# A change to a kernel

A Trainium2 kernel in raw Bass. Each change is traced through the code before it is run; then its result is given, and at the end why.

## The inputs

From the reference program:

~~~python
D_MODEL = 1024
BATCH = 1
SEQ = 256
DEPTH = 2
D_MIX = D_MODEL
POOL_WIDTH = D_MIX // 4
POOL_WINDOWS = (2, 4, 8, 16)
POOL_GROUP = POOL_WIDTH // len(POOL_WINDOWS)
QK_NOPE = 128
QK_ROPE = 64
V_HEAD = 128
ATTN_WIDTH = D_MIX - POOL_WIDTH
N_HEADS = ATTN_WIDTH // V_HEAD
Q_LORA = 384
KV_LORA = 256
IN_WIDTH = POOL_WIDTH + Q_LORA + KV_LORA + QK_ROPE
ROPE_THETA = 10000.0
Q_BLOCK = 128
N_EXPERTS = 64
TOP_K = 8
N_GROUPS = 8
TOPK_GROUPS = 4
D_EXPERT = D_MODEL // 4
ROUTED_SCALE = 2.5
DISPATCH_BLOCK = 256
DEEPNORM_ALPHA = (2.0 * DEPTH) ** 0.25
DEEPNORM_BETA = (8.0 * DEPTH) ** -0.25
LN_EPS = 1e-5
RMS_EPS = 1e-6
kernel_name = "hybrid_pool_mla_moe_deepnorm_adaln"
_drawn_inputs = setup_inputs
def setup_inputs(seed: int = 0) -> dict:
    key = jax.random.key(seed)
    ks = jax.random.split(key, 26)
    L, D, E, F = DEPTH, D_MODEL, N_EXPERTS, D_EXPERT
    def nrm(k, shape, scale):
        return jax.random.normal(k, shape, jnp.float32) * scale
    return {
        "x": nrm(ks[0], (BATCH, SEQ, D), 1.0),
        "c": nrm(ks[1], (BATCH, D), 1.0),
        "positions": (jnp.arange(SEQ, dtype=jnp.int32)[None, :]
                      + jax.random.randint(ks[2], (BATCH, 1), 0, 4096, dtype=jnp.int32)),
        "w_ada": nrm(ks[3], (L, D, 6 * D), D ** -0.5),
        "b_ada": nrm(ks[4], (L, 6 * D), 0.01),
        "w_in": nrm(ks[5], (L, D, IN_WIDTH), D ** -0.5),
        "q_norm_g": 1.0 + nrm(ks[6], (L, Q_LORA), 0.01),
        "kv_norm_g": 1.0 + nrm(ks[7], (L, KV_LORA), 0.01),
        "w_uq": nrm(ks[8], (L, Q_LORA, N_HEADS * (QK_NOPE + QK_ROPE)), Q_LORA ** -0.5),
        "w_ukv": nrm(ks[9], (L, KV_LORA, N_HEADS * (QK_NOPE + V_HEAD)), KV_LORA ** -0.5),
        "w_pool": nrm(ks[10], (L, len(POOL_WINDOWS), POOL_GROUP, POOL_GROUP), POOL_GROUP ** -0.5),
        "pool_scale": 1.0 + nrm(ks[11], (L, POOL_WIDTH), 0.1),
        "w_out": nrm(ks[12], (L, D_MIX, D), DEEPNORM_BETA * D_MIX ** -0.5),
        "ln1_g": 1.0 + nrm(ks[13], (L, D), 0.01),
        "ln1_b": nrm(ks[14], (L, D), 0.01),
        "w_router": nrm(ks[15], (L, D, E), D ** -0.5),
        "router_bias": nrm(ks[16], (L, E), 0.01),
        "w_exp_gate": nrm(ks[17], (L, E, D, F), D ** -0.5),
        "w_exp_up": nrm(ks[18], (L, E, D, F), D ** -0.5),
        "w_exp_down": nrm(ks[19], (L, E, F, D), DEEPNORM_BETA * F ** -0.5),
        "w_sh_gate": nrm(ks[20], (L, D, F), D ** -0.5),
        "w_sh_up": nrm(ks[21], (L, D, F), D ** -0.5),
        "w_sh_down": nrm(ks[22], (L, F, D), DEEPNORM_BETA * F ** -0.5),
        "ln2_g": 1.0 + nrm(ks[23], (L, D), 0.01),
        "ln2_b": nrm(ks[24], (L, D), 0.01),
    }
def setup_inputs(seed=0):
    import zlib
    import numpy as np
    out = dict(_drawn_inputs(seed))
    spreads = {}
    factors = {'q_norm_g': 7.072, 'kv_norm_g': 4.11}
    for name, (base, spread) in spreads.items():
        noise = np.random.default_rng([zlib.crc32(name.encode()), seed]).standard_normal(out[name].shape)
        drawn = base * np.exp(spread * noise) if base else spread * noise
        out[name] = __import__('jax').numpy.asarray(drawn.astype(out[name].dtype))
    for name, factor in factors.items():
        out[name] = (out[name] * factor).astype(out[name].dtype)
    return out
~~~

## The kernel

This version passes the check below. Parts that the changes do not touch are left out, as marked.

~~~python
from contextlib import ExitStack
import numpy as np
import concourse.bass as bass
from concourse import mybir
P = 128
F32 = mybir.dt.float32
F32R = mybir.dt.float32r
I32 = mybir.dt.int32
ALU = mybir.AluOpType
ACT = mybir.ActivationFunctionType
AX_X = mybir.AxisListType.X
NT = 2
T = NT * P
D = 1024
KT = D // P
# ... lines 16 to 19 left out
QL, KVL, ROPE, NOPE, VH = 384, 256, 64, 128, 128
# ... lines 21 to 25 left out
E, NG, TOPG, TOPK = 64, 8, 4, 8
F = 256
FT = F // P
# ... lines 29 to 45 left out
ADA_W = 2048
# ... lines 47 to 49 left out
CHUNKS = 4
CHUNK_W = 2 * D // CHUNKS
# ... lines 52 to 59 left out
C_ID = 0
C_MASK = C_ID + P
C_UP = C_MASK + 3 * P
C_ONE = C_UP + P
# ... lines 64 to 116 left out
def decoder_trunk(nc, x, c, positions, w_ada, b_ada, w_in, q_norm_g, kv_norm_g, w_uq, w_ukv, w_pool,
# ... lines 118 to 121 left out
    with ExitStack() as ctx:
# ... lines 123 to 141 left out
        modl = sb("modl", 2 * KT)
# ... lines 143 to 146 left out
        acc0 = sb("acc0", ADA_W)
# ... lines 148 to 151 left out
        xT3 = xT.rearrange("p (k t) -> p k t", k=KT)
# ... lines 153 to 159 left out
        router3 = router_sb[:, :].rearrange("p (k e) -> p k e", k=KT)
        ident = const[:, C_ID:C_ID + P]
# ... lines 162 to 164 left out
        ones = const[:, C_ONE:C_ONE + P]
        freq = const[:, C_FREQ:C_FREQ + HALF]
        one_of_32 = const[:, C_SEL:C_SEL + 1]
        one_of_4 = const[:, C_SEL4:C_SEL4 + 4]
        g2_col, b2_col = colk[:, 0:KT], colk[:, KT:2 * KT]
# ... lines 170 to 173 left out
        def gate_w(s):
            return part_w(s, 0, KT * F).rearrange("p (k f) -> p k f", k=KT)
        def up_w(s):
            return part_w(s, KT * F, KT * F).rearrange("p (k f) -> p k f", k=KT)
# ... lines 178 to 185 left out
        mod_bias = [None, sc_row[:, 0:512], sh_row[:, 0:512]]
# ... lines 187 to 219 left out
        S = scat[:, T + 2 * D:].rearrange("p (j n) -> p j n", j=NT)
# ... lines 221 to 234 left out
        shmid = acc0[:, 3 * 512:4 * 512].rearrange("p (k t) -> p k t", k=FT)
        rbias = moe(E)
        assert mt[0] <= W2_W, mt
        shsil = temp[:, 1536:2048]
        def rt(i, n=NT * E):
            return temp[:, i:i + n]
        score = rt(0).rearrange("p (j e) -> p j e", j=NT)
# ... lines 242 to 284 left out
        gb16 = temp[0:2 * KT, P:2 * P]
# ... lines 286 to 288 left out
        ps = ctx.enter_context(nc.psum_tensor("ps", [P, 8, 512], F32))
        acc3 = ps[:, 0:4, :].rearrange("p (j h) n -> p j h n", j=NT)
        MOD_BANK = (None, 6, 7)
        LAT_BANK = (4, 5, 7)
        X2_BANK = ((4, 5), (5, 7))
# ... lines 294 to 311 stand in the diff
        p0_landed = [sem(f"p0_landed{i}") for i in range(CHUNKS * 2)]
        win_landed = [sem(f"win_landed{i}") for i in range(CHUNKS)]
        gu_landed = [[sem(f"gu_landed{half}_{i}") for i in range(SLOTS // 2)] for half in range(2)]
        down_landed = [sem(f"down_landed{i}") for i in range(SLOTS // 2)]
        def passed(eng):
            eng.sem_inc(s["waits_passed"], 1)
        def btab_value(eng, r):
            return eng.value_load(btab[0:1, ds(r, 1)], min_val=B0, max_val=MAXB)
        def blocks(eng, r):
            begin = btab_value(eng, r)
            return begin, btab_value(eng, r + 1)
        def placed(eng, place):
            return eng.value_load(otab[0:1, ds(place, 1)], min_val=0, max_val=E - 1)
        block = ctx.enter_context(nc.Block())
        def start_counts(eng, counts="", twice="", ones=()):
            for n in counts.split():
                eng.sem_inc(s[n], B0)
            for n in twice.split():
                eng.sem_inc(s[n], 2 * B0)
            for one in ones:
                eng.sem_inc(one, 1)
# ... lines 333 to 341 stand in the diff
                for kt in kts:
                    n = ADA_JOBS[l][part] + kt
                    sp.wait_ge(ada_used[n % ADA_BUFS], n // ADA_BUFS + 1)
                    src = w_ada[ds(l, 1), kt * P:(kt + 1) * P, part * ADA_W:(part + 1) * ADA_W]
                    sp.dma_start(ada[n % ADA_BUFS], src.rearrange("a p (g n) -> p (a g) n", g=4)).then_inc(ada_landed[n % ADA_BUFS], 16)
            def next_tiles(kts):
                for kt in kts:
                    n = NEXT_JOB + kt
                    sp.wait_ge(ada_used[n % ADA_BUFS], n // ADA_BUFS + 1)
# ... lines 351 to 360 stand in the diff
                sp.dma_start(dst, mod_val[part][0:P:32, :]).then_inc(s["mod_written"], 16)
            def lay(w, l):
                return w[ds(l, 1)]
            def load_gate_up(l, half, slots, experts):
                dst, w = ((gate_w, w_exp_gate), (up_w, w_exp_up))[half]
                for slot, e in zip(slots, experts):
                    src = w[ds(l, 1), ds(e, 1)].rearrange("a b (p k) f -> p (a b k) f", k=KT)
                    sp.dma_start(dst(slot), src).then_inc(gu_landed[half][slot // 2], 16)
# ... lines 369 to 371 left out
            def row(dst, src, sm_):
                sp.dma_start(dst, src.to_broadcast([P, D])).then_inc(sm_, 16)
            def load_w_in(l, first, end, piece):
                src = lay(w_in, l).rearrange("a (k p) n -> p (a k) n", p=P)
                sp.dma_start(win3[:, first:end, :], src[:, first:end, :]).then_inc(win_landed[piece], 16)
# ... lines 377 to 392 left out
            for l in range(L):
                def mod_row(dst, m, sm_):
                    row(dst, mod_dram[ds(l, 1), m * D:(m + 1) * D], sm_)
                if l == 0:
                    for ck in range(CHUNKS):
                        for half in range(2):
                            kts = slice(half * KT // 2, (half + 1) * KT // 2)
                            for h in range(2):
                                first = h * D + ck * CHUNK_W // 2
                                src = w_ada[0:1, :, first:first + CHUNK_W // 2].rearrange("a (k p) n -> p (a k) n", p=P)
# ... lines 403 to 413 left out
                else:
# ... lines 415 to 418 left out
                    sp.wait_ge(s["gath_done"], (used + 1) * 2)
# ... lines 420 to 422 left out
                    sp.wait_ge(s["layer_ready"], 1)
# ... lines 424 to 426 left out
                    sp.dma_start(band_sb, band_dram).then_inc(s["band_in"], 16)
# ... lines 428 to 430 left out
                    ada_tiles(1, 1, (0, 1, 2, 3))
                sp.wait_ge(s["proj_done"], (l + 1) * NT)
                if l:
                    sp.wait_ge(s["x2_ready"], NT)
# ... lines 435 to 441 stand in the diff
                row(lnb_row, lay(ln1_b, l), s["rows1_in"])
                for dst, src in ((g1_col, lay(ln1_g, l)), (b1_col, lay(ln1_b, l))):
# ... lines 444 to 451 stand in the diff
                    sp.wait_ge(s["acc0_zeroed"], 2)
                    sp.dma_start(acc0[0:1, :], b_ada[1:2, 0:ADA_W]).then_inc(s["acc0_bias_in"], 16)
                    next_tiles((0, 1, 2, 3))
# ... lines 455 to 458 left out
                sp.wait_ge(s["mod_written"], (l + 1) * 32)
                mod_row(g_row, 2, s["rows1_in"])
                for dst, m in ((sc2_col, 4), (sh2_col, 3)):
                    sp.dma_start(dst, mod_dram[ds(l, 1), m * D:(m + 1) * D].rearrange("a (p k) -> p (a k)", k=KT)).then_inc(s["cols_in"], 16)
                if l == 0:
                    next_tiles((5, 6, 7))
                sp.wait_ge(s["pv_ready"], (l + 1) * H)
                sp.dma_start(gate_w(3), lay(w_sh_gate, l).rearrange("a (p k) f -> p (a k) f", k=KT)).then_inc(s["sh_landed"], 16)
                sp.dma_start(up_w(3), lay(w_sh_up, l).rearrange("a (p k) f -> p (a k) f", k=KT)).then_inc(s["sh_landed"], 16)
                sp.dma_start(down_w(3), lay(w_sh_down, l).rearrange("a (k p) d -> p (a k) d", p=P)).then_inc(s["sh_landed"], 16)
                if l == 0:
                    for n in range(NEXT_JOB + 4, NEXT_JOB + 7):
                        sp.wait_ge(ada_used[n % ADA_BUFS], n // ADA_BUFS + 2)
# ... lines 472 to 479 stand in the diff
                        load_gate_up(l, half, (2,), (2,))
                    load_down(l, (2,), (2,))
                sp.wait_ge(s["x1_ready"], l + 1)
                mod_row(g_row, 5, s["rows2_in"])
                row(lng_row, lay(ln2_g, l), s["rows2_in"])
                row(lnb_row, lay(ln2_b, l), s["rows2_in"])
                sp.wait_ge(s["otab_ready"], l + 1)
                passed(sp)
                if l == 0:
# ... lines 489 to 491 left out
                    sp.wait_ge(s["sh_up_done"], l + 1)
# ... lines 493 to 542 left out
            for j in range(NT):
                for half in range(2):
                    q = slice(half * 512, (half + 1) * 512)
                    sp.wait_ge(s["x2_ready"], (L - 1) * NT + 2 * j + half + 1)
                    sp.dma_start(out[0, j * P:(j + 1) * P, q], x3[:, j, q]).then_inc(s["out_done"], 16)
            sp.wait_ge(s["out_done"], 2 * NT * 16)
        @block.tensor
        def _(pe):
            mm = nc.tensor.matmul
            tr = nc.tensor.transpose
# ... lines 553 to 562 stand in the diff
                    mm(ps[:, bank, 0:width], ident, steady[:, 0:width], start=True, stop=True)
            def modulation(l, part, kts):
                for kt in kts:
                    n = ADA_JOBS[l][part] + kt
                    pe.wait_ge(ada_landed[n % ADA_BUFS], (n // ADA_BUFS + 1) * 16)
                    passed(pe)
                    for g in range(4):
                        last = mm(ps[32 * g:32 * g + 32, MOD_BANK[part], :], c32v[:, kt, :], ada[n % ADA_BUFS][:, g, :],
                                  start=kt == 0, stop=kt == KT - 1)
                    last.then_inc(ada_used[n % ADA_BUFS], 1)
            def project_in(kt, j, first, end):
# ... lines 574 to 576 left out
                if end:
                    last.then_inc(s["proj_done"], 1)
            loads = [0] * (SLOTS // 2)
            for l in range(L):
# ... lines 581 to 748 left out
                def mix(j, half):
# ... lines 750 to 752 left out
                    last.then_inc(s["mix_done"], 1)
                def turn_normed(j):
                    pe.wait_ge(s["t_ready"], l * NT + j + 1)
                    tv = t3[:, j, :].rearrange("p (q k) -> p k q", k=KT)
                    for kt in range(KT):
                        tr(ps[:, 4 + kt // 2, (kt % 2) * T + j * P:(kt % 2) * T + (j + 1) * P],
                           tv[:, kt, :], ident).then_inc(s["h2T_done"], 1)
                mix(0, 0)
                mix(0, 1)
                pe.wait_ge(s["mod_val_ready"], (l + 1) * 2)
                mix(1, 0)
                turn_normed(0)
# ... lines 765 to 775 stand in the diff
                        last = mm(ps[:, bank, f * T:(f + 1) * T], w[:, kt, f * P:(f + 1) * P], xT3[:, kt, :],
                                  start=kt == 0, stop=kt == KT - 1)
                    return last
                pe.wait_ge(s["h2A_ready"], (l + 1) * KT)
                pe.wait_ge(s["router_in"], (l + 1) * 16)
                pe.wait_ge(s["sh_landed"], (l + 1) * 48)
                for kt in range(KT):
                    pe.wait_ge(s["h2D_ready"], l * KT + kt + 1)
                    for j in range(NT):
                        last = mm(ps[:, j, 0:E], xT3[:, kt, j * P:(j + 1) * P], router3[:, kt, :],
                                  start=kt == 0, stop=kt == KT - 1)
                    if kt == KT - 1:
# ... lines 788 to 793 stand in the diff
                        for k in range(4):
                            last = tr(ps[:, 4 + 2 * j + half, k * P:(k + 1) * P],
                                      xT3[:, 4 * half + k, j * P:(j + 1) * P], ident)
                        last.then_inc(s["back_done"], 1)
                pe.wait_ge(s["sel_ready"], l + 1)
                mm(ps[:, 0, 0:E], upper, sel[:, 0, :], start=True, stop=True)
                mm(ps[:, 0, E:2 * E], ones, sel[:, 0, :], start=True, stop=False)
                mm(ps[:, 0, E:2 * E], upper, sel[:, 1, :], start=False, stop=True)
                for j in range(NT):
                    mm(ps[0:E, 0, 2 * E:3 * E], ones[:, 0:E], sel[:, j, :], start=j == 0, stop=j == 1)
# ... lines 804 to 809 stand in the diff
                mm(ps[0:1, 0, 4 * E:5 * E], ecol[0:E, 2:3], place[0:E, :], start=True, stop=True)
                mm(ps[0:1, 0, 5 * E:6 * E], const[0:E, C_NUM:C_NUM + 1], place[0:E, :], start=True, stop=True).then_inc(s["order_done"], 1)
                shared(up_w(3), 3, 1, range(4, KT)).then_inc(s["sh_up_done"], 1)
                def gather(half):
                    q = slice(half * 512, (half + 1) * 512)
                    for j in range(NT):
                        for part in (hx_hi, hx_lo):
                            last = mm(ps[:, B_0 + half, :], S[:, j, :], part[:, j, q],
                                      start=j == 0 and part is hx_hi, stop=j == NT - 1 and part is hx_lo)
                    last.then_inc(s["gath_done"], 1)
                def turn_gathered(b, half):
                    pe.wait_ge(s["G_ready"], (b + l) * 2 + half + 1)
# ... lines 822 to 825 left out
                    last.then_inc(s["gT_done"], 1)
                def turned(b):
                    for j in range(NT):
                        last = mm(ps[:, B_T, j * TW:(j + 1) * TW], S[:, j, :], turn_by[j], start=True, stop=True)
                    last.then_inc(s["ST_done"], 1)
                b0 = B0 if l == 0 else total
                pe.wait_ge(s["S_ready"], b0 + 2 * l + 1)
                pe.wait_ge(s["hx_ready"], (l + 1) * 4)
# ... lines 834 to 836 left out
                pe.wait_ge(s["shmid_ready"], l + 1)
                passed(pe)
                for j in reversed(range(NT)):
                    if j == 0:
                        pe.wait_ge(s["G_ready"], (b0 + l + 1) * 2)
                        passed(pe)
                        turn_gathered(b0, 0)
                        turn_gathered(b0, 1)
# ... lines 845 to 850 stand in the diff
                        for half in range(2):
                            last = mm(acc3[:, j, half, :], shmid[:, f, j * P:(j + 1) * P],
                                      down_w(3)[:, f, half * 512:(half + 1) * 512], start=f == 0, stop=f == FT - 1)
                last.then_inc(s["sh_free"], 1)
                pe.wait_ge(s["table_ready"], l + 2)
# ... lines 856 to 925 left out
        def _(act):
            fn = nc.scalar.activation
# ... lines 928 to 939 left out
            for l in range(L):
                if l == 0:
                    table_for(ACT.Sqrt)
                    for kt in range(KT):
                        act.wait_ge(s["xT_done"], kt // 2 + 1)
                        act.wait_ge(s["modl_ready"], kt // 2 + 1)
                        fn(xT3[:, kt, :], ps[:, 4 + kt // 2 % 2, (kt % 2) * T:(kt % 2 + 1) * T], ACT.Identity,
                           scale=modl[:, KT + kt:KT + kt + 1], bias=modl[:, kt:kt + 1]).then_inc(s["xT_ready"], 1)
                else:
                    table_for(ACT.Sqrt)
                    for j in range(NT):
# ... lines 951 to 953 left out
                        for i, kt in enumerate(WIN_ORDER):
                            if i in (0, 3):
                                act.wait_ge(s["xT_done"], CHUNKS + 2 * j + (1 if i == 0 else 2))
                            fn(xT3[:, kt, j * P:(j + 1) * P], ps[:, X2_BANK[j][kt // 4], (kt % 4) * P:(kt % 4 + 1) * P], ACT.Identity,
                               scale=modl[:, KT + kt:KT + kt + 1], bias=modl[:, kt:kt + 1]).then_inc(s["xT_ready"], 1)
# ... lines 959 to 974 left out
                for k in range(5):
                    act.wait_ge(s["lat_done"], l * 3 + k // 2 + 1)
                    fn(latT3[:, k, :], ps[:, LAT_BANK[k // 2], (k % 2) * T:(k % 2 + 1) * T], ACT.Copy,
                       scale=colv[:, k:k + 1]).then_inc(s["latT_ready"], 1)
                act.wait_ge(s["krT_done"], l + 1)
                fn(krT3, ps[:, 0, :].rearrange("p (v t) -> p v t", v=2), ACT.Copy).then_inc(s["krT_ready"], 1)
                for n in range(2, 12):
                    act.wait_ge(s["jobs_done"], l * 12 + n + 1)
                    b = ps[:, JOB_BANK[n % 5], :]
                    if n < 5:
                        dst, src = qT3[:, 2 * (n - 2):2 * (n - 2) + 2, :], b.rearrange("p (h t) -> p h t", h=2)
                    elif n < 8:
                        dst, src = kT3[:, 2 * (n - 5):2 * (n - 5) + 2, :], b.rearrange("p (h t) -> p h t", h=2)
                    else:
                        j, hh = divmod(n - 8, 2)
                        dst, src = v3[:, j, hh * 3 * VH:(hh + 1) * 3 * VH], b[:, 0:3 * VH]
# ... lines 991 to 1002 left out
                for h in range(H):
# ... lines 1004 to 1006 left out
                    if h >= 2:
                        act.wait_ge(s["pv_done"], l * H + h - 1)
                    fn(PT[:, h % 2, :], ps[:, h, 0:3 * P], ACT.Copy).then_inc(s["PT_ready"], 1)
# ... lines 1010 to 1012 left out
                def norm(j):
                    table_for(ACT.Sqrt)
                    act.wait_ge(s["ln_stats"], l * 2 * NT + j + 1)
                    fn(std[:, j:j + 1], mv[:, j, 1:2], ACT.Sqrt, bias=eps_ln).then_inc(s["ln_std"], 1)
                norm(0)
                act.wait_ge(s["mix_done"], l * 4 + 2)
                for kt in range(KT):
                    act.wait_ge(s["h2T_done"], l * NT * KT + (kt | 1) + 1)
                    fn(xT3[:, kt, 0:P], ps[:, 4 + kt // 2, (kt % 2) * T:(kt % 2) * T + P], ACT.Identity,
                       scale=gain_col[:, kt:kt + 1], bias=offset_col[:, kt:kt + 1]).then_inc(s["h2A_ready"], 1)
                norm(1)
                table_for(ACT.Exp)
                act.wait_ge(s["x1_ready"], l + 1)
                act.wait_ge(s["logits_done"], l + 1)
                fn(score, ps[:, 0:2, 0:E], ACT.Exp, scale=-1.0).then_inc(s["esc_ready"], 1)
                table_for(ACT.Silu)
                act.wait_ge(s["sh_gate_done"], l + 1)
                fn(shsil, ps[:, 2, :], ACT.Silu).then_inc(s["shsil_ready"], 1)
                for n in range(4):
                    j, half = divmod(n, 2)
                    act.wait_ge(s["back_done"], l * 4 + n + 1)
                    fn(hx_hi[:, j, half * 512:(half + 1) * 512], ps[:, 4 + n, :], ACT.Copy).then_inc(s["hi_copied"], 1)
                def gathered(b, half):
                    act.wait_ge(s["gath_done"], (b + l) * 2 + half + 1)
                    passed(act)
                    fn(G_sb[:, half * 512:(half + 1) * 512], ps[:, B_0 + half, :], ACT.Copy).then_inc(s["G_ready"], 1)
                def gathered_T(b, half):
                    act.wait_ge(s["gT_done"], (b + l) * 2 + half + 1)
                    passed(act)
                    fn(hTb[:, 4 * half:4 * half + 4, :], ps[:, B_1 - half, :].rearrange("p (k n) -> p k n", k=4), ACT.Copy).then_inc(s["hT_ready"], 1)
# ... lines 1043 to 1047 left out
                act.wait_ge(s["table_ready"], l + 2)
# ... lines 1049 to 1063 left out
                for j in range(NT):
# ... lines 1065 to 1071 left out
                    fn(std[:, j:j + 1], ssd[:, j:j + 1], ACT.Sqrt, scale=1.0 / D, bias=eps_ln).then_inc(s["std2_ready"], 1)
        @block.gpsimd
        def _(pool):
            eng = nc.gpsimd
            start_counts(pool, "S_ready rc_ready dist_ready")
            eng.memset(acc0[:, :], 0.0).then_inc(s["acc0_zeroed"], 1)
            eng.memset(eps_ln, LN_EPS)
            eng.memset(eps_rms, RMS_EPS).then_inc(s["eps_set"], 1)
            pool.wait_ge(s["consts_in"], 16)
            eng.tensor_copy(idg[:, 8:8 + P], ident).then_inc(s["ident_ready"], 1)
            for l in range(L):
                def one_hot(count, n):
                    shape = [P, NT, n, P // n]
                    iota = const[:, C_IOTA:C_IOTA + P // n].unsqueeze(1).unsqueeze(1).to_broadcast(shape)
                    eng.tensor_tensor(S.rearrange("p j (g n) -> p j g n", g=n), iota,
                                      Rc[:, :, 0:n].unsqueeze(3).to_broadcast(shape), ALU.subtract).then_inc(s["dist_ready"], 1)
# ... lines 1088 to 1093 stand in the diff
                first = B0 if l == 0 else last
                pool.wait_ge(s["R_ready"], l + 1)
                passed(pool)
                eng.tensor_copy(Rc[:, :, 0:2], R[:, :, 0:2]).then_inc(s["first_link"], 1)
                pool.wait_ge(s["first_link"], l + 1)
                passed(pool)
                one_hot(first + 2 * l + 1, 2).then_inc(s["S_ready"], 1)
                pool.wait_ge(s["gates_split"], 2 * l + 2)
# ... lines 1102 to 1105 left out
                last.then_inc(s["gates_ready"], 1)
                pool.wait_ge(s["ST_done"], first + l + 1)
                passed(pool)
                pool.wait_ge(s["table_ready"], l + 2)
# ... lines 1110 to 1128 left out
                        eng.tensor_scalar(Rc[:, :, 0:n], Rc[:, :, 0:n], -float(width * QUAD_UNIT), None, ALU.add).then_inc(s["rc_ready"], 1)
# ... lines 1130 to 1139 left out
        def _(dve):
# ... lines 1141 to 1148 left out
            v.tensor_copy(btab[0:1, NROUNDS:NROUNDS + 1], ubase).then_inc(s["table_ready"], 1)
            dve.wait_ge(s["pos_in"], 16)
            dve.wait_ge(s["consts_in"], 16)
# ... lines 1152 to 1155 left out
            def reduce_angle(dst, quarter):
# ... lines 1157 to 1159 left out
                src = ang
                for part in TWO_PI_PARTS:
                    plink(v.scalar_tensor_tensor(dst, turns, -part, src, ALU.mult, ALU.add))
                    src = dst
                if quarter:
                    plink(v.tensor_scalar(dst, dst, 1.5707963267948966, None, ALU.add))
# ... lines 1166 to 1172 stand in the diff
                    links[1] += 1
                    ins.then_inc(s["dve_link"], 1)
                    dve.wait_ge(s["dve_link"], links[1])
                    if own:
                        passed(dve)
                def mod_value(part, plus_one):
                    n = ADA_JOBS[l][part] + KT - 1
                    if part == 1:
# ... lines 1181 to 1187 stand in the diff
                    link(first)
                    return v.tensor_scalar(mod_val[part][plus_one, :], mod_val[part][plus_one, :], 1.0, None, ALU.add)
                def gate_part(kts):
# ... lines 1191 to 1211 left out
                    v.tensor_copy(proj3[:, 1, :].rearrange("p (b n) -> p b n", b=2), ps[:, 2:4, 0:HW]).then_inc(s["projD_ready"], 1)
# ... lines 1213 to 1218 left out
                if l == 0:
                    dve.wait_ge(s["c32_ready"], 1)
                    dve.wait_ge(s["acc0_bias_in"], 32)
                    for c in range(CHUNKS):
                        part = acc0[:, c * CHUNK_W:(c + 1) * CHUNK_W]
# ... lines 1224 to 1253 left out
                v.tensor_copy(krp[:, :, 1, ROPE:P], krp[:, :, 0, 0:ROPE]).then_inc(s["krp_ready"], 1)
                dve.wait_ge(s["tm_done"], l + 1)
                v.tensor_copy(tmT3, ps[:, 1, :].rearrange("p (g t) -> p g t", g=2)).then_inc(s["tm_ready"], 1)
# ... lines 1257 to 1273 left out
                    v.tensor_tensor(rtmp[:, j], q1, si, ALU.mult).then_inc(s["jobsD_ready"], 1)
                    dve.wait_ge(s["jobsD_ready"], l * NT + j + 1)
                    v.tensor_tensor(o2, o2, rtmp[:, j], ALU.add).then_inc(s["qr_ready"], 1)
# ... lines 1277 to 1285 left out
                    v.tensor_scalar(nmx[:, h, :], mx[:, h, :], -SCALE, None, ALU.mult).then_inc(s["s_ready"], 1)
# ... lines 1287 to 1293 left out
                    v.tensor_scalar(sP[:, h % 2, P:3 * P], sP[:, h % 2, P:3 * P], rsm[:, h, 1:2], None, ALU.mult).then_inc(s["probs_ready"], 1)
# ... lines 1295 to 1320 left out
                dve.wait_ge(s["rows1_in"], (l + 1) * 48)
                norm_stats(0, s["mix_done"])
                normalise(0, l * 2 * NT + 1).then_inc(s["t_ready"], 1)
                if l == 0:
                    next_part((5, 6, 7))
                    dve.sem_inc(s["p0_done"], 1)
                norm_stats(1, s["mix_done"])
                normalise(1, l * 2 * NT + 2).then_inc(s["t_ready"], 1)
                dve.wait_ge(s["mix_done"], (l + 1) * 4)
                for kt in range(KT):
                    dve.wait_ge(s["h2T_done"], (l * NT + 1) * KT + (kt | 1) + 1)
                    v.tensor_scalar(xT3[:, kt, P:T], ps[:, 4 + kt // 2, (kt % 2) * T + P:(kt % 2 + 1) * T],
                                    gain_col[:, kt:kt + 1], offset_col[:, kt:kt + 1], ALU.mult, ALU.add).then_inc(s["h2D_ready"], 1)
# ... lines 1334 to 1339 stand in the diff
                link(v.reciprocal(score, score))
                link(v.tensor_tensor(choice, score, rbias.unsqueeze(1).to_broadcast([P, NT, E]), ALU.add), own=True)
                ch = choice.rearrange("p j (g n) -> p (j g) n", g=NG)
# ... lines 1343 to 1347 left out
                other = gs.unsqueeze(2).to_broadcast([P, NT, NG, NG])
# ... lines 1349 to 1360 left out
                keep = grank.rearrange("p j g -> p (j g)").unsqueeze(2).to_broadcast([P, NT * NG, 8])
                drop = gs.rearrange("p j g -> p (j g)").unsqueeze(2).to_broadcast([P, NT * NG, 8])
# ... lines 1363 to 1366 left out
                link(ins, own=True)
                for j in range(NT):
                    ins = v.match_replace(sel[:, j, :], top8[:, j, :], masked[:, j, :], -3e38)
# ... lines 1370 to 1381 stand in the diff
                v.tensor_scalar(R, R, -1024.0, None, ALU.add).then_inc(s["R_ready"], 1)
                v.tensor_copy(ecol[0:E, 2:3], ps[0:E, 0, 3 * E:3 * E + 1])
                v.scalar_tensor_tensor(ecol[0:E, 0:1], ps[0:E, 0, 3 * E:3 * E + 1], float(E), const[0:E, C_KEYC + l:C_KEYC + l + 1], ALU.mult, ALU.add)
# ... lines 1385 to 1387 left out
                v.tensor_scalar(place[0:E, :], const[0:E, C_ORDER + l * E:C_ORDER + (l + 1) * E], ecol[0:E, 1:2], None, ALU.is_equal).then_inc(s["place_ready"], 1)
                for n in range(4):
                    if n == 1:
                        dve.wait_ge(s["order_done"], l + 1)
                        v.tensor_copy(otab[0:1, :], ps[0:1, 0, 5 * E:6 * E]).then_inc(s["otab_ready"], 1)
                        v.tensor_tensor(kweighted, ps[0:1, 0, 4 * E:5 * E], const[0:1, C_WEIGHT:C_WEIGHT + E],
                                        ALU.mult).then_inc(s["order_read"], 1)
                    j, half = divmod(n, 2)
                    q = slice(half * 512, (half + 1) * 512)
                    dve.wait_ge(s["hi_copied"], l * 4 + n + 1)
                    v.tensor_tensor(hx_lo[:, j, q], ps[:, 4 + n, :], hx_hi[:, j, q].bitcast(F32), ALU.subtract).then_inc(s["hx_ready"], 1)
# ... lines 1399 to 1404 stand in the diff
                                     const[0:1, C_STEP:C_STEP + steps].unsqueeze(1).to_broadcast([1, E, steps]), ALU.is_gt))
                link(v.tensor_reduce(kcnt, kabove, AX_X, ALU.add))
                v.tensor_reduce(kmax[:, 0:HEAD], kcnt[:, 0:2 * HEAD].rearrange("p (r n) -> p r n", n=2), AX_X, ALU.max)
                kc = kcnt[:, 2 * HEAD:E].rearrange("p (c n) -> p c n", n=CYCLE)
                km = kmax[:, HEAD:NROUNDS].rearrange("p (c r) -> p c r", r=2)
                for rd, (a, b) in enumerate(((0, 4), (4, 6))):
# ... lines 1411 to 1415 left out
                v.tensor_copy(ubase, kcum[:, NROUNDS - 1:NROUNDS]).then_inc(s["table_ready"], 1)
# ... lines 1417 to 1422 left out
                v.tensor_copy(G2[:, 0], G).then_inc(s["gates_split"], 1)
                dve.wait_ge(s["gates_split"], 2 * l + 1)
                v.tensor_tensor(G2[:, 1], G, G2[:, 0].bitcast(F32), ALU.subtract).then_inc(s["gates_split"], 1)
# ... lines 1426 to 1439 left out
                    v.tensor_copy(hi, ps[:, bank, :]).then_inc(s["hi_ready"], 1)
# ... lines 1441 to 1452 left out
                        v.scalar_tensor_tensor(mid, ps[:, B_1, 0:F], gslot, sil, ALU.mult, ALU.mult).then_inc(s["mid_ready"], 1)
                        dve.wait_ge(s["midT_done"], b + 1)
                        dve.wait_ge(s["down_done"], b * 2)
                        v.tensor_copy(midT.rearrange("p k n -> p (k n)"), ps[:, B_T, 0:FT * P]).then_inc(s["midT_ready"], 1)
# ... lines 1457 to 1463 left out
                    dve.sem_inc(s["layer_ready"], 1)
# ... lines 1465 to 1483 left out
                        v.scalar_tensor_tensor(x3[:, j, q], t3[:, j, q], nmu[:, j:j + 1], lng_row[:, q], ALU.add, ALU.mult).then_inc(s["part2_ready"], 1)
                        dve.wait_ge(s["part2_ready"], n)
                        v.scalar_tensor_tensor(x3[:, j, q], x3[:, j, q], rstd[:, j:j + 1], lnb_row[:, q], ALU.mult, ALU.add).then_inc(s["x2_ready"], 1)
# ... lines 1487 to 1504 left out
~~~

## The check

Each version is built for the chip and then run in the instruction-level simulator with its race detector on. The run must end, and the outputs must be finite and agree with the reference within bounds. A version can fail by a data race, a semaphore race, a deadlock, NaN or inf, wrong values, a read of memory that it has not written, or a refusal by the build. The simulator fills memory that was never written with NaN and refuses most reads of bytes that still belong to an earlier tile.

## Change 1, to the kernel above

~~~diff
--- before.py
+++ after.py
@@ -294,18 +294,18 @@
         JOB_BANK = (2, 3, 4, 5, 7)
         B_F, B_T, B_0, B_1 = 4, 5, 6, 7
         P0_COL = 448
-        names = """consts_in x_in c_in pos_in eps_set cT_done c32_ready bias1_in bias2_in mod_val_ready acc0_zeroed acc0_bias_in
-        mod1_summed p0_done p0_columns cols2_in modl_ready mod_written n2_ready rope_ready layer_ready xT_done xT_ready
-        proj_done projA_ready projD_ready ssq_ready std_ready lat_ready krp_ready band_in tm_done tm_ready lat_done
-        latT_ready krT_done krT_ready vec_in wpool_in pool_done pool_ready jobs_done jobsA_ready jobsD_ready uq_in
-        ukv_in qr_ready qrT_done qrT_ready scores_done s_ready exp_ready probs_ready pT_done PT_ready pv_done pv_ready
-        wout_in mix_done rows1_in rows2_in ln_stats ln_std cols_in t_ready h2A_ready h2D_ready first_link gates_ready
-        table_warm back_done order_read gb_turned otab_ready x1_ready x2_ready sum2_ready nmu2_ready var2_ready std2_ready part2_ready
-        h2T_done router_in rbias_in logits_done esc_ready sh_up_done R_ready shsil_ready shmid_ready sel_ready
-        sh_gate_done rank_done table_ready sh_landed gate_done S_ready gath_done hT_ready gu_done sil_ready mid_ready
-        midT_done midT_ready down_done ST_done ST_ready y0_ready y1_ready scat_done sh_free out_done ang_ready hi_ready
-        place_ready order_done rc_ready ident_ready gates_split hi_copied hx_ready G_ready gT_done dve_link
-        waits_passed dist_ready""".split()
+        names = """consts_in x_in c_in pos_in eps_set cT_done c32_ready bias_in mod_val_ready acc0_zeroed acc0_bias_in mod1_summed
+        p0_done p0_columns modl_ready mod_written n2_ready rope_ready layer_ready xT_done xT_ready proj_done
+        projA_ready projD_ready ssq_ready std_ready lat_ready krp_ready band_in tm_done tm_ready lat_done latT_ready
+        krT_done krT_ready vec_in wpool_in pool_done pool_ready jobs_done jobsA_ready jobsD_ready uq_in ukv_in qr_ready
+        qrT_done qrT_ready scores_done s_ready exp_ready probs_ready pT_done PT_ready pv_done pv_ready wout_in mix_done
+        rows1_in rows2_in ln_stats ln_std cols_in t_ready h2A_ready h2D_ready first_link gates_ready table_warm
+        back_done order_read bias_zeroed p0_summed p0_evicted otab_ready x1_ready x2_ready sum2_ready nmu2_ready
+        var2_ready std2_ready part2_ready h2T_done router_in rbias_in logits_done esc_ready sh_up_done R_ready
+        shsil_ready shmid_ready sel_ready sh_gate_done rank_done table_ready sh_landed gate_done S_ready gath_done
+        hT_ready gu_done sil_ready mid_ready midT_done midT_ready down_done ST_done ST_ready y0_ready y1_ready
+        scat_done sh_free out_done ang_ready hi_ready place_ready order_done rc_ready ident_ready gates_split hi_copied
+        hx_ready G_ready gT_done dve_link waits_passed dist_ready""".split()
         s = {n: sem(n) for n in names}
         ada_landed = [sem(f"ada_landed{i}") for i in range(ADA_BUFS)]
         ada_used = [sem(f"ada_used{i}") for i in range(ADA_BUFS)]
@@ -333,9 +333,9 @@
         @block.sync
         def _(sp):
             sp.dma_start(c8, c.rearrange("b (k p) -> (b k) p", p=P)).then_inc(s["c_in"], 16)
+            for i, src in enumerate((ln2_g, ln2_b)):
+                sp.dma_start(gb16[i * KT:(i + 1) * KT, :], src[0:1, :].rearrange("a (k p) -> (a k) p", p=P)).then_inc(s["c_in"], 16)
             sp.dma_start(const[:, :], consts_dram).then_inc(s["consts_in"], 16)
-            for i, src in enumerate((ln2_g, ln2_b)):
-                sp.dma_start(gb16[i * KT:(i + 1) * KT, :], src[0:1, :].rearrange("a (k p) -> (a k) p", p=P)).then_inc(s["cols2_in"], 16)
             sp.dma_start(posi, positions.rearrange("b (j p) -> p (b j)", p=P)).then_inc(s["pos_in"], 16)
             sp.dma_start(x3, x.rearrange("b (j p) d -> p (b j) d", p=P)).then_inc(s["x_in"], 16)
             def ada_tiles(l, part, kts):
@@ -351,10 +351,9 @@
                     src = w_ada[1:2, kt * P:(kt + 1) * P, 0:ADA_W]
                     sp.dma_start(ada_at[n % ADA_BUFS], src.rearrange("a p n -> p (a n)")).then_inc(ada_landed[n % ADA_BUFS], 16)
             def ada_bias(l, part):
+                sp.wait_ge(s["bias_zeroed"], l + 1)
                 src = b_ada[ds(l, 1), part * ADA_W:(part + 1) * ADA_W]
-                for g in range(4):
-                    sp.dma_start(mod_bias[part][32 * g:32 * g + 32, :],
-                                 src[:, g * 512:(g + 1) * 512].to_broadcast([32, 512])).then_inc(s[f"bias{part}_in"], 16)
+                sp.dma_start(mod_bias[part][0:P:32, :], src.rearrange("a (g n) -> (a g) n", g=4)).then_inc(s["bias_in"], 16)
             def store_mod(l, part):
                 sp.wait_ge(s["mod_val_ready"], l * 2 + part)
                 dst = mod_dram[ds(l, 1), part * ADA_W:(part + 1) * ADA_W].rearrange("a (g n) -> (a g) n", g=4)
@@ -435,7 +434,10 @@
                 def load_w_out(first, end):
                     src = lay(w_out, l).rearrange("a (k p) n -> p (a k) n", p=P)
                     sp.dma_start(wout3[:, first:end, :], src[:, first:end, :]).then_inc(s["wout_in"], 16)
-                ada_tiles(l, 1, (4, 5, 6, 7))
+                ada_tiles(l, 1, (4, 5))
+                load_w_out(0, 4)
+                load_w_out(4, 8)
+                ada_tiles(l, 1, (6, 7))
                 ada_tiles(l, 2, (0, 1, 2, 3))
                 sp.dma_start(router3, lay(w_router, l).rearrange("a (p k) e -> p (a k) e", k=KT)).then_inc(s["router_in"], 16)
                 row(lng_row, lay(ln1_g, l), s["rows1_in"])
@@ -444,8 +446,8 @@
                     sp.dma_start(dst, src.rearrange("a (p k) -> p (a k)", k=KT)).then_inc(s["cols_in"], 16)
                 sp.wait_ge(s["jobs_done"], (l + 1) * 12)
                 sp.dma_start(rbias, lay(router_bias, l).to_broadcast([P, E])).then_inc(s["rbias_in"], 16)
-                load_w_out(0, 4)
-                load_w_out(4, 8)
+                for half in range(2):
+                    load_gate_up(l, half, (1,), (1,))
                 ada_tiles(l, 2, (4, 5, 6, 7))
                 sp.wait_ge(s["scores_done"], (l + 1) * H)
                 if l == 0:
@@ -472,8 +474,6 @@
                 for half in range(2):
                     load_gate_up(l, half, (0,), (0,))
                 load_down(l, (0,), (0,))
-                for half in range(2):
-                    load_gate_up(l, half, (1,), (1,))
                 load_down(l, (1,), (1,))
                 if l == 0:
                     for half in range(2):
@@ -553,10 +553,9 @@
             start_counts(pe, "gate_done gu_done midT_done ST_done scat_done", "gath_done gT_done down_done",
                          [s["sh_free"], *ada_used])
             pe.wait_ge(s["consts_in"], 16)
-            pe.wait_ge(s["c_in"], 16)
+            pe.wait_ge(s["c_in"], 48)
             tr(ps[:, 4, 0:KT], c8, ident[0:KT, 0:KT]).then_inc(s["cT_done"], 1)
-            pe.wait_ge(s["cols2_in"], 32)
-            tr(ps[:, 0, 0:2 * KT], gb16, ident[0:2 * KT, 0:2 * KT]).then_inc(s["gb_turned"], 1)
+            tr(ps[:, 0, 0:2 * KT], gb16, ident[0:2 * KT, 0:2 * KT]).then_inc(s["cT_done"], 1)
             pe.wait_ge(s["c32_ready"], 1)
             def keep_busy(bank, n, width=512):
                 for _ in range(n):
@@ -765,11 +764,10 @@
                 mix(1, 1)
                 if l == 0:
                     pe.wait_ge(s["p0_done"], CHUNKS + 1)
-                    for i in range(2 * KT):
-                        last = mm(ps[:, 1, P0_COL + i:P0_COL + i + 1], acc0[:, i * P:(i + 1) * P], ones[:, 0:1], start=True, stop=True)
-                    last.then_inc(s["p0_columns"], 1)
-                else:
-                    keep_busy(0, 4)
+                    for g in range(4):
+                        last = mm(ps[32 * g:32 * g + 32, 3, :], ones[:, 0:32], acc0[:, g * 512:(g + 1) * 512], start=True, stop=True)
+                    last.then_inc(s["p0_summed"], 1)
+                keep_busy(0, 6 if l == 0 else 4)
                 turn_normed(1)
                 def shared(w, bank, f, kts=range(KT)):
                     for kt in kts:
@@ -788,6 +786,8 @@
                         last.then_inc(s["logits_done"], 1)
                     shared(gate_w(3), 2, 0, (kt,))
                 shared(gate_w(3), 2, 1).then_inc(s["sh_gate_done"], 1)
+                if l == 0:
+                    pe.wait_ge(s["p0_evicted"], 1)
                 shared(up_w(3), 3, 0)
                 for j in range(NT):
                     for half in range(2):
@@ -804,6 +804,10 @@
                 for j in range(NT):
                     last = mm(ps[0:E, 0, 3 * E:3 * E + 1], sel[:, j, :], ones[:, 0:1], start=j == 0, stop=j == 1)
                 last.then_inc(s["rank_done"], 1)
+                if l == 0:
+                    for i in range(4):
+                        last = mm(ps[:, 1, P0_COL + i:P0_COL + 2 * KT:4], acc0[:, i * P:(i + 1) * P], one_of_4, start=True, stop=True)
+                    last.then_inc(s["p0_columns"], 1)
                 shared(up_w(3), 3, 1, range(4))
                 pe.wait_ge(s["place_ready"], l + 1)
                 passed(pe)
@@ -845,6 +849,7 @@
                         pe.wait_ge(s["gates_ready"], l + 1)
                         passed(pe)
                         turned(b0)
+                        pe.wait_ge(s["modl_ready"], CHUNKS + 1)
                         pe.wait_ge(s["order_read"], l + 1)
                         passed(pe)
                     for f in range(FT):
@@ -1088,6 +1093,11 @@
                     pool.wait_ge(s["dist_ready"], count)
                     passed(pool)
                     return eng.tensor_scalar(S, S, 0.0, None, ALU.is_equal)
+                if l:
+                    pool.wait_ge(s["layer_ready"], l)
+                    passed(pool)
+                eng.memset(mod_bias[1], 0.0)
+                eng.memset(mod_bias[2], 0.0).then_inc(s["bias_zeroed"], 1)
                 if l == 0:
                     pool.wait_ge(s["mod1_summed"], 1)
                     eng.memset(acc0[:, :], 0.0).then_inc(s["acc0_zeroed"], 1)
@@ -1166,7 +1176,7 @@
                 return v.tensor_scalar(dst, dst, 3.1415925, -3.1415925, ALU.min, ALU.max)
             plink(reduce_angle(red, 1))
             reduce_angle(ang, 0).then_inc(s["ang_ready"], 1)
-            dve.wait_ge(s["gb_turned"], 1)
+            dve.wait_ge(s["cT_done"], 2)
             v.tensor_copy(colk[:, :], ps[:, 0, 0:2 * KT])
             for l in range(L):
                 def link(ins, own=False):
@@ -1181,7 +1191,7 @@
                         dve.wait_ge(s["mod1_summed"], l + 1)
                     else:
                         dve.wait_ge(ada_used[n % ADA_BUFS], n // ADA_BUFS + 2)
-                    dve.wait_ge(s[f"bias{part}_in"], (l + 1) * 64)
+                    dve.wait_ge(s["bias_in"], (l + 1) * 32)
                     first = v.tensor_tensor(mod_val[part], ps[:, MOD_BANK[part], :], mod_bias[part], ALU.add)
                     if plus_one is None:
                         return first
@@ -1334,6 +1344,9 @@
                 dve.wait_ge(s["t_ready"], (l + 1) * NT)
                 norm_x(0)
                 norm_x(1).then_inc(s["x1_ready"], 1)
+                if l == 0:
+                    dve.wait_ge(s["p0_summed"], 1)
+                    v.tensor_copy(acc0[:, 0:512], ps[:, 3, :]).then_inc(s["p0_evicted"], 1)
                 dve.wait_ge(s["esc_ready"], l + 1)
                 dve.wait_ge(s["rbias_in"], (l + 1) * 16)
                 link(v.tensor_scalar(score, score, 1.0, None, ALU.add))
@@ -1370,12 +1383,6 @@
                 link(ins)
                 v.tensor_tensor(sel, sel, masked, ALU.not_equal).then_inc(s["sel_ready"], 1)
                 dve.wait_ge(s["sel_ready"], l + 1)
-                if l == 0:
-                    dve.wait_ge(s["p0_columns"], CHUNKS + 1)
-                    shift, scale = (ps[:, 1, a:a + KT] for a in (P0_COL, P0_COL + KT))
-                    v.scalar_tensor_tensor(modl[:, KT:2 * KT], scale, 1.0, g2_col, ALU.add, ALU.mult)
-                    link(v.scalar_tensor_tensor(b2_col, scale, 1.0, b2_col, ALU.add, ALU.mult))
-                    v.tensor_tensor(modl[:, 0:KT], shift, b2_col, ALU.add).then_inc(s["modl_ready"], 1)
                 dve.wait_ge(s["rank_done"], l + 1)
                 rk = ps[:, 0, 0:NT * E].rearrange("p (j e) -> p j e", j=NT)
                 link(v.scalar_tensor_tensor(R, rk, 1024.0, sel, ALU.add, ALU.mult))
@@ -1399,6 +1406,12 @@
                 dve.wait_ge(s["shsil_ready"], l + 1)
                 dve.wait_ge(s["sh_up_done"], l + 1)
                 v.tensor_tensor(shmid.rearrange("p k t -> p (k t)"), shsil, ps[:, 3, :], ALU.mult).then_inc(s["shmid_ready"], 1)
+                if l == 0:
+                    dve.wait_ge(s["p0_columns"], CHUNKS + 1)
+                    shift, scale = (ps[:, 1, a:a + KT] for a in (P0_COL, P0_COL + KT))
+                    v.scalar_tensor_tensor(modl[:, KT:2 * KT], scale, 1.0, g2_col, ALU.add, ALU.mult)
+                    link(v.scalar_tensor_tensor(b2_col, scale, 1.0, b2_col, ALU.add, ALU.mult))
+                    v.tensor_tensor(modl[:, 0:KT], shift, b2_col, ALU.add).then_inc(s["modl_ready"], 1)
                 dve.wait_ge(s["order_read"], l + 1)
                 steps = T // QUAD_UNIT
                 link(v.tensor_tensor(kabove, kweighted.unsqueeze(2).to_broadcast([1, E, steps]),
~~~

### Trace

1. The hunks in diff order:
 - Names: `bias1_in`, `bias2_in`, `cols2_in` and `gb_turned` go; `bias_in`, `bias_zeroed`, `p0_summed` and `p0_evicted` come.
 - SP head: the `gb16` loads move before the constants and count on `c_in`.
 - `ada_bias`: waits `bias_zeroed`, then one DMA to rows 0, 32, 64, 96 of `mod_bias[part]`.
 - SP: `load_w_out` moves up; `load_gate_up` of slot 1 moves ahead of slot 0.
 - PE head: `c_in` 48, both transposes count `cT_done`.
 - PE after `mix(1, 1)`, layer 0: four matmuls into bank 3, then `p0_summed`; `keep_busy(0, 6)`.
 - PE: a `p0_evicted` wait before `shared(up_w(3), 3, 0)`; four matmuls into bank 1 after `rank_done`; a `modl_ready` wait before the `j == 0` shared output.
 - Pool: two memsets per layer.
 - DVE: `cT_done` 2, `bias_in` wait, bank 3 copied to `acc0[:, 0:512]`, the `modl` block moved behind `shmid`.

2. Head. Three DMAs give `c_in` 16 each, so 48 is reached only when `c8` and both halves of `gb16` have landed in full. PE transposes to bank 4 (`cT_done` 1) and bank 0 (`cT_done` 2). DVE waits 2 and reads bank 0. Matmuls complete in program order by the Trainium skill's page on TensorE, so 2 covers both. Closed.

3. Bias. Before, four DMAs per part gave 64. Now one DMA per part gives 16, two parts 32 per layer, and `mod_value` waits `(l + 1) * 32`: 32 in layer 0, 64 in layer 1. A full total cannot be met early. Does part 1 waiting for part 2's load close a cycle? The calls of `ada_bias` are left out, so this stays open. The destination form `[0:P:32, :]` has four rows in dim 0 and the source is (g n) split to four rows of 512; the shapes match. Rows other than 0, 32, 64, 96 receive zero from the memset, and `store_mod` stores only `[0:P:32, :]`.

4. Memsets. Only the second increments `bias_zeroed`. Each Q7 core takes the second only after its share of the first, so completion on all cores covers both. Layer 1 waits `layer_ready` 1. What else lies in `sc_row` and `sh_row` at the start of layer 0 is left out.

5. Arithmetic of the new p0 path. `mm(ps[32 * g:32 * g + 32, 3, :], ones[:, 0:32], acc0[:, g * 512:(g + 1) * 512])` puts the column sums of block g in every row of quadrant g. After the copy, lhsT `acc0[:, i * P:(i + 1) * P]` with `one_of_4`, if its column g picks one row of quadrant g, gives entry g*512 + i*128 + p. Its column is 448 + i + 4g: for i = 0 that is 448, 452, 456, 460; for i = 3 it is 451, 455, 459, 463. That matches the block order 4g + i of the old loop, and `shift` and `scale` read 448 to 455 and 456 to 463. Output 512 fp32 is one bank, legal. The values close on the named meaning of `one_of_4`.

6. Bank 3 at `p0_summed`. Who holds bank 3 then? The PE order is `mix(1, 0)`, `turn_normed(0)`, `mix(1, 1)`, wait `p0_done` CHUNKS + 1 = 5, the four matmuls into bank 3. The body of `mix` is left out, so its banks have to be derived. One mix half covers 512 of the 1024 columns for 128 rows, a whole bank; `mix(1, 0)` and `mix(1, 1)` need two banks.

7. Banks 4 to 7 for `mix(1, 0)`? `turn_normed(0)` writes `ps[:, 4 + kt // 2, ...]` for kt 0 to 7, so all of 4 to 7. It waits only for `t_ready` 1, given by `normalise(0, ...)`, before `norm_stats(1, s["mix_done"])`. A row-tile 1 result there would be lost, so `mix(1, 0)` is not in 4 to 7. ACT and DVE also go on reading the transposes there, through `h2A_ready` and `h2D_ready`, which makes 4 to 7 no place for `mix(1, 1)`.

8. Banks 0 and 1? The version before the change wrote bank 1 (columns 448 to 463) in layer 0 after the same wait, and `keep_busy(0, 4)` wrote bank 0 in layer 1 with no wait, both before `turn_normed(1)`. Nothing printed orders those writes after `norm_stats(1)`: `dve.sem_inc(s["p0_done"], 1)` stands above it. As that version passes, row tile 1 is in neither. The two banks left are 2 and 3, which agrees with `acc3 = ps[:, 0:4, :]` split as (j h): tile 1, half 1 is bank 3.

9. So who reads bank 3, and when? On DVE in layer 0: `normalise(0, ...)`, `next_part((5, 6, 7))`, `sem_inc p0_done`, then `norm_stats(1, s["mix_done"])`, which must take the mix result after its `mix_done` count, 4 for the last half. PE can pass `p0_done` 5 before DVE begins `norm_stats(1)`, and goes straight on to the bank 3 matmuls. Does any wait between hold PE until that read ends? The first wait that would is `pe.wait_ge(s["t_ready"], l * NT + j + 1)` with value 2, inside `turn_normed(1)`, which stands after the new matmuls. After `mix(1, 1)` the old code touched banks 2 and 3 only behind `t_ready` 2.

10. Does `p0_evicted` help? It orders the later `shared(up_w(3), 3, 0)` after DVE's copy out. It protects the sums, not the mix result below them. `start=True` overwrites, so the mix half is replaced where DVE has not read it. The Trainium skill's PSUM page also makes a TensorE write and a VectorE read of one bank and quadrant at once a collision error; all four quadrants are written here. No wait orders the pair.

11. Copy to `acc0[:, 0:512]`: DVE waits `p0_summed` 1, so all four PE reads of `acc0` are over. PE's later reads of it follow `p0_evicted`, a wait already passed on PE. `shmid` is `acc0[:, 1536:2048]`, written after `sh_up_done`, later on PE than `p0_columns`. Closed as far as printed; other aliases of `acc0` are left out.

12. Bank 1 later: logits are read before `sel_ready`, so the columns at 448 meet no reader. DVE reads them after `p0_columns` 5, and PE overwrites bank 1 only for `j == 0`, behind `modl_ready` 5. DVE reaches the `modl` block after `shmid` without needing that output, so no cycle. Closed.

13. Load order: slots 0 and 1 share `gu_landed[half][0]`. Slot 1 now comes first, so a wait of 16 meant for slot 0 could be met by slot 1. The PE waits are left out; open, and later in the run than step 9. Likewise the bytes under `wout3` and slot 1 at the earlier issue are not shown.

14. Weighing. Steps 7 to 9 place the row tile 1 mix in banks 2 and 3 by exclusion, and the new `p0_summed` matmuls write bank 3 before any wait on DVE's read. It stands in layer 0, before experts or the second layer, and is unordered on every schedule. The race detector should report it ahead of wrong values. The forecast is a data race in PSUM bank 3; what could undo it is only the unprinted `mix` and `norm_stats`.

Verdict before the run: it fails with a data race (chance of passing: 8 in 100).

### Result

The version failed with a data race.

~~~text
PsumBankConflict: PSUM bank conflict (core 0): DVE READ(ps) and the earlier PE WRITE(ps) both use PSUM bank 3, partitions 0-31, and nothing orders them: the earlier instruction is PE instruction #287 and engine DVE is only synchronized with PE instructions through #286.
Prior Instruction I-1442 :  PE Matmult wait:S[p0_done]>=5 out=[dt.float32@ps_set+1536:[[4096, 32], [1, 512]]] in=[dt.float32@acc0_set:[[2048, 128], [1, 512]], dt.float32@const_set+640:[[1264, 128], [1, 32]]] start_tensor_calc=True stop_tensor_calc=True tile_size=(128, 32) tile_position=(0, 0) 
Current Instruction I-10408 : DVE TensorTensor wait:S[mix_done]>=4 out=[dt.float32@flex_set+5632:[[6144, 128], [1, 512]]] in=[dt.float32@ps_set+1536:[[4096, 128], [1, 512]], dt.float32@rows_set+512:[[3072, 128], [1, 512]]] op=AluOpType.mult  update:S[dve_link]++1
~~~

## Trying a fix

Step 9 found this fault. PE #287 is the g == 0 matmul behind `S[p0_done]>=5`; the DVE multiply behind `mix_done` 4 reads bank 3 (offset 1536) and knows PE only through #286. The cure is to put the four matmuls behind `turn_normed(1)`, whose `t_ready` 2 follows that read.

~~~diff
--- before.py
+++ after.py
@@ -765,9 +765,10 @@
                 if l == 0:
                     pe.wait_ge(s["p0_done"], CHUNKS + 1)
+                keep_busy(0, 6 if l == 0 else 4)
+                turn_normed(1)
+                if l == 0:
                     for g in range(4):
                         last = mm(ps[32 * g:32 * g + 32, 3, :], ones[:, 0:32], acc0[:, g * 512:(g + 1) * 512], start=True, stop=True)
                     last.then_inc(s["p0_summed"], 1)
-                keep_busy(0, 6 if l == 0 else 4)
-                turn_normed(1)
                 def shared(w, bank, f, kts=range(KT)):
                     for kt in kts:
~~~

The bank 3 matmuls now follow PE's wait for `t_ready` 2, which DVE gives only after `norm_stats(1)` has read the bank. No cycle arises: DVE waits for `p0_summed` only after both `t_ready` increments and `norm_x(1)`. No count changes, and `p0_evicted` still guards the later bank 3 write. What remains is a second fault from the earlier loads, the shared `gu_landed` counts or the layer 1 memsets, whose other users are partly left out. Chance of passing: 80 in 100.

The patched version passed the check.

The run confirms that the bank 3 race is gone and that no second fault shows in the simulator; the patched version was not run on a chip. It cures the fault: the four matmuls stay in bank 3, behind an existing wait. Given up is their chance to run while DVE still normalises row tile 1. A `t_ready` 2 wait directly before them would do as well. The bodies of `norm_stats` and `normalise` are left out.

## Why change 1 failed

The deciding rule is in the Trainium skill's PSUM page: a TensorE write and a VectorE read of one bank and quadrant must be ordered. Before the change, the p0 sums went to bank 1, and bank 3's next writer stood behind `t_ready` 2. A chip can be harmed: `start=True` can overwrite a result not yet read, and an overlap in time raises `PSUM_COLLISION` (not run).

The trace in hindsight. The forecast was right, and steps 7 to 9 decided it. One reason in step 7 is wrong: DVE reads only the transposes of row tile 1, which `turn_normed(1)` writes after `mix(1, 1)`, so only ACT's reads of row tile 0 speak against banks 4 to 7 for `mix(1, 1)`. The placement of half 1 in bank 3 stands.

Step 8 used the passing version's freedom from reports to locate the banks, as the body of `mix` is left out. Steps 3, 4, 11 and 13 rested partly on left-out lines. The patched version keeps the `bias_in` count, the memsets, the copy to `acc0`, the earlier `load_w_out` and slot 1 before slot 0, and it passed, so those doubts bring no failure in the simulator. Step 5's reading of `one_of_4` agrees with the pass.

To carry over. When a new matmul is put into a PSUM bank and quadrant that hold a result which another engine has still to read, place it behind a wait on the TensorE side that can pass only after the last such read. A semaphore that the reader raises before that read, and a wait that guards only the new data, do not order it.
